# A change to a kernel

A Trainium2 kernel in raw Bass. Each change is traced through the code before it is run; then its result is given, and at the end why.

## The inputs

From the reference program:

~~~python
D_MODEL = 1024
BATCH = 1
SEQ = 512
DEPTH = 2
N_EVEN = (DEPTH + 1) // 2
N_ODD = DEPTH // 2
MLA_HEADS = 8
MLA_Q_RANK = 384
MLA_KV_RANK = 256
MLA_NOPE = 64
MLA_ROPE = 32
MLA_V = 64
MLA_QK = MLA_NOPE + MLA_ROPE
Q_BLOCK = 128
RET_HEADS = 8
RET_DK = 64
RET_DV = 64
RET_CHUNK = 128
RET_DECAY_BASE = 5.0
GLA_HEADS = 4
GLA_DK = 128
GLA_DV = 256
GLA_GATE_RANK = 16
GLA_TAU = 16.0
GLA_CHUNK = 64
D_FF = 2816
CONV_W = 3
ROPE_THETA = 10000.0
EPS = 1e-6
EVEN_SPLIT = (MLA_Q_RANK, MLA_KV_RANK, MLA_ROPE,
              RET_HEADS * RET_DK, RET_HEADS * RET_DK, RET_HEADS * RET_DV, RET_HEADS * RET_DV)
EVEN_IN = MLA_Q_RANK + MLA_KV_RANK + MLA_ROPE + 2 * RET_HEADS * RET_DK + 2 * RET_HEADS * RET_DV
EVEN_OUT = MLA_HEADS * MLA_V + RET_HEADS * RET_DV
ODD_SPLIT = (GLA_HEADS * GLA_DK, GLA_HEADS * GLA_DK, GLA_HEADS * GLA_DV, GLA_HEADS * GLA_DV,
             GLA_GATE_RANK, GLA_GATE_RANK)
ODD_OUT = GLA_HEADS * GLA_DV
D_MIX = D_MODEL
FOX_HEADS = 8
N_GROUPS = 4
def setup_inputs(seed=0):
    out = dict(first_inputs(seed))
    for name, value in second_inputs(seed + 1).items():
        if name != "x":
            out[name + "_2"] = value
    return out
def setup_inputs(seed=0):
    import zlib
    import numpy as np
    out = dict(_drawn_inputs(seed))
    spreads = {}
    factors = {'mla_q_norm': 8.0,
     'mla_kv_norm': 8.0,
     'mla_q_head_norm': 8.0,
     'mla_k_head_norm': 8.0,
     'ret_out_norm': 13.175,
     'gla_b_gate_fwd': 2.996,
     'gla_b_gate_bwd': 3.142,
     'gla_out_norm': 12.255,
     'ffn_conv_b': 2.75,
     's5_a_re_2': 64.0,
     's5_a_im_2': 31.928,
     's5_log_dt_2': 36.304,
     's5_b_re_2': 45.888,
     's5_b_im_2': 49.872,
     's5_c_re_2': 48.296,
     's5_c_im_2': 51.496,
     's5_b_glu_2': 200.0,
     'mlstm_conv_b_2': 48.455,
     'mlstm_i_bias_2': 64.0,
     'moe_b_group_2': 27.109,
     'moe_b_expert_2': 27.149,
     'ffn_norm': 4.205}
    for name, (base, spread) in spreads.items():
        noise = np.random.default_rng([zlib.crc32(name.encode()), seed]).standard_normal(out[name].shape)
        drawn = base * np.exp(spread * noise) if base else spread * noise
        out[name] = jnp.asarray(drawn.astype(out[name].dtype))
    for name, factor in factors.items():
        out[name] = (out[name] * factor).astype(out[name].dtype)
    return out
~~~

## The kernel

This version passes the check below. Parts that the changes do not touch are left out, as marked.

~~~python
from contextlib import ExitStack
import numpy as np
import concourse.bass as bass
from concourse import mybir
ALU = mybir.AluOpType
ACT = mybir.ActivationFunctionType
F32 = mybir.dt.float32
F16 = mybir.dt.float16
U32 = mybir.dt.uint32
I32 = mybir.dt.int32
AX = mybir.AxisListType.X
MUL, ADD, SUB, MAX, MIN = ALU.mult, ALU.add, ALU.subtract, ALU.max, ALU.min
S = 512
D = 1024
KT = 8
FF = 22
# ... lines 17 to 28 left out
COL = {}
# ... lines 30 to 39 left out
    COL[_name] = (_n, _w)
    _n += _w
NCOL = _n
CST = {}
# ... lines 44 to 60 left out
CHUNKS = [(name, t, min(t + PER[name], nt), kt) for name, nt, kt in WEIGHTS for t in range(0, nt, PER[name])]
FIRST = {}
for _i, _c in enumerate(CHUNKS):
    FIRST.setdefault(_c[0], _i)
def place(name, t):
    return FIRST[name] + t // PER[name], t % PER[name]
class Sig:
    def __init__(self, sem):
        self.sem, self.n, self.at = sem, 0, {}
    def up(self, *event):
        self.n += 1
        self.at[event] = self.n
        return self.sem, 1
    def dma(self, *event):
        self.n += 16
        self.at[event] = self.n
        return self.sem, 16
    def mark(self, *event):
        self.at[event] = self.n
    def past(self, *event):
        return self.sem, self.at[event]
    def now(self):
        return self.sem, self.n
class Count(Sig):
    def past(self, *event):
        return self.sem, 0
# ... lines 87 to 94 left out
    def wait_ge(self, sem, value):
        if self.seen.get(id(sem), 0) < value:
            self.seen[id(sem)] = value
            self.e.wait_ge(sem, value)
class Parts:
    def __init__(self, hi, lo, inv, sig, tag, inv_at, hi_sig=None):
        self.hi, self.lo, self.inv, self.sig, self.tag, self.inv_at = hi, lo, inv, sig, tag, inv_at
# ... lines 102 to 111 left out
        self.T = self.sb("T", [128, NT, S])
        self.AS = self.sb("AS", [128, 2 * KT, S], F16)
        self.raw = self.sb("raw", [128, 2, SLOT])
        self.WS = self.sb("WS", [128, 2, 2, SLOT], F16)
        self.junk = self.sb("junk", [128, 1024], F16)
        self.cols = self.sb("cols", [128, NCOL])
        self.csts = self.sb("csts", [128, NCST])
        self.small = self.sb("small", [128, 320])
        self.sc = self.sb("sc", [128, 96])
        self.wf = self.sb("wf", [128, 64])
        self.PS = ctx.enter_context(nc.psum_tensor("PB", [128, 8 * S], F32))
        self.PB = [self.PS[:, S * i:S * i + S] for i in range(8)]
# ... lines 124 to 127 left out
        self.as_hi = [self.AS[:, i, :] for i in range(KT)]
        self.as_lo = [self.AS[:, KT + i, :] for i in range(KT)]
# ... lines 130 to 134 left out
    def s(self, name):
        if name not in self.sigs:
            if name not in self.sems:
                self.sems[name] = self.ctx.enter_context(self.nc.semaphore(name))
            self.sigs[name] = self.kind(self.sems[name])
        return self.sigs[name]
# ... lines 141 to 143 left out
        for name, sig in old.items():
# ... lines 145 to 147 left out
    def col(self, name, i=0, p0=0, p1=128, n=1):
        a = COL[name][0] + i
        return self.cols[p0:p1, a:a + n]
    def cst(self, name, p=128, a=0, n=None):
        c, w = CST[name]
        n = w if n is None else n
        return self.csts[0:p, c + a:c + a + n]
    def flat(self, t0, t1, n, p=128):
        return self.T[0:p, t0:t1, :].rearrange("p a b -> p (a b)")[:, 0:n]
    def quarters(self, i):
        _, t0, t1, kt = CHUNKS[i]
        n, j = (t1 - t0) * kt * 32, i % 2
        raw = [self.raw[:, j, n * q:n * q + n] for q in range(4)]
        hi = [self.WS[:, j, 0, n * q:n * q + n] for q in range(4)]
        lo = [self.WS[:, j, 1, n * q:n * q + n] for q in range(4)]
        return n, raw, hi, lo
    def split_cols(self, i):
        c = 16 * (i % 2)
        return (self.sc[:, c + a:c + b] for a, b in ((0, 4), (4, 8), (8, 9), (9, 10), (10, 11), (11, 12)))
    def weights(self, i):
        _, t0, t1, kt = CHUNKS[i]
        return [self.WS[:, i % 2, h, 0:(t1 - t0) * kt * 128].rearrange("p (t k c) -> p t k c", t=t1 - t0, k=kt)
                for h in range(2)]
    def tile_scale(self, i):
        return self.sc[:, 32 + i % 4:33 + i % 4]
# ... lines 173 to 176 left out
        sig = self.s(f"dve_{stage}")
# ... lines 178 to 186 left out
def act_square(k, e, w, i, q):
    n, raw, _, _ = k.quarters(i)
    st, *_ = k.split_cols(i)
    w.wait_ge(*(k.s(f"raw{i % 2}").past(i) if i else k.s(f"first{q}").past("w")))
    w.wait_ge(*k.s("act_junk").now())
    e.activation(k.junk[:, 0:n], raw[q], ACT.Square, accum_out=st[:, q:q + 1]).then_inc(*k.s("act_junk").up("w", i, q))
def act_squares(k, e, w, i):
    if i < len(CHUNKS):
        for q in range(4):
            act_square(k, e, w, i, q)
def pool_sum(k, e, w, i):
    if i >= len(CHUNKS):
        return
    st, ar, *_ = k.split_cols(i)
    w.wait_ge(*k.s("act_junk").past("w", i, 3))
    e.partition_all_reduce(ar, st, 128, bass.bass_isa.ReduceOp.add).then_inc(*k.s("pool_split").up("sum", i))
def scale_of(e, w, sig, total, log2n, s, inv, tmp, *event):
    ti, si = tmp.bitcast(I32), s.bitcast(I32)
    e.tensor_scalar(ti, total.bitcast(I32), 23, None, ALU.logical_shift_right).then_inc(*sig.up("exponent", *event))
    w.wait_ge(*sig.now())
    e.tensor_scalar(ti, ti, -0.5, 130 + 63.5 + log2n / 2, MUL, ADD).then_inc(*sig.up("half", *event))
    w.wait_ge(*sig.now())
    e.tensor_scalar(si, ti, 23, None, ALU.logical_shift_left).then_inc(*sig.up("s", *event))
    w.wait_ge(*sig.now())
    e.reciprocal(inv, s).then_inc(*sig.up(*event))
def dve_scale(k, e, w, i):
    if i >= len(CHUNKS):
        return
    _, ar, tot, s, inv, tmp = k.split_cols(i)
    sig = k.s("dve_split")
    w.wait_ge(*k.s("pool_split").past("sum", i))
    e.tensor_reduce(tot, ar, AX, ADD).then_inc(*sig.up("total", i))
    w.wait_ge(*sig.now())
    scale_of(e, w, sig, tot, 19, s, inv, tmp, "scale", i)
def act_hi_quarter(k, e, w, i, q):
    _, raw, hi, _ = k.quarters(i)
    _, _, _, s, _, _ = k.split_cols(i)
    w.wait_ge(*k.s("dve_split").past("scale", i))
    if i >= 2:
        w.wait_ge(*k.s("pe_tile").past("chunk", i - 2))
    e.activation(hi[q], raw[q], ACT.Identity, scale=s).then_inc(*k.s("act_split").up("hi", i, q))
# ... lines 228 to 231 left out
def dve_lo_quarter(k, e, w, i, q):
    _, raw, hi, lo = k.quarters(i)
    _, _, _, s, _, _ = k.split_cols(i)
    w.wait_ge(*k.s("act_split").past("hi", i, q))
    e.scalar_tensor_tensor(lo[q], raw[q], s, hi[q], MUL, SUB).then_inc(*k.s("dve_split").up("lo", i, q))
# ... lines 237 to 253 left out
def pool_ahead(k, e, w, name, tiles):
    for t in tiles:
        i, q = place(name, t)
        if q == 0 and i + 1 not in SECONDS:
            pool_sum(k, e, w, i + 1)
    if 7 in tiles:
        pool_sum(k, e, w, second_after(name))
def dve_tile_scale(k, e, w, name, t, act):
    i, _ = place(name, t)
    _, _, _, _, inv, _ = k.split_cols(i)
    w.wait_ge(*act.inv_at)
    w.wait_ge(*k.s("dve_split").past("scale", i))
    e.tensor_tensor(k.tile_scale(i), inv, act.inv, MUL).then_inc(*k.s("dve_split").up("sc", i))
# ... lines 267 to 279 left out
def pe_tile(k, e, w, name, t, act, bank, first):
    i, q = place(name, t)
    kt = CHUNKS[i][3]
    wh, wl = k.weights(i)
    sig = k.s("pe_tile")
# ... lines 285 to 299 left out
def pe_pair(k, e, w, name, t, act, banks):
    i, q = place(name, t)
    kt, n = CHUNKS[i][3], CHUNKS[i][2] - CHUNKS[i][1]
    wh, wl = k.weights(i)
    sig = k.s("pe_tile")
# ... lines 305 to 320 left out
def pe_columns(k, e, w, name, t, act, bank):
    i, q = place(name, t)
    wh, wl = k.weights(i)
    sig = k.s("pe_tile")
# ... lines 325 to 327 left out
        for part, x in ((wh, act.hi), (wl, act.hi), (wh, act.lo)):
# ... lines 329 to 335 left out
def pe_rows(k, e, w, name, t0, q, act, bank, first):
    i, _ = place(name, t0)
    wh, wl = k.weights(i)
    sig = k.s("pe_tile")
# ... lines 340 to 352 left out
    for _ in range(n):
        e.matmul(out, k.cst("ones"), k.cst("ones"), start=True, stop=True, skip_group_check=True)
def act_evac(k, e, w, name, t, q=None):
    i, _ = place(name, t)
    w.wait_ge(*k.s("pe_tile").past(name, t, *(() if q is None else (q,))))
    w.wait_ge(*k.s("dve_split").past("sc", i))
    return k.tile_scale(i)
def act_rstd(k, e, w, out, src, n, eps, *event, sig):
    e.activation(out, src, ACT.Ln, scale=1.0 / n, bias=eps).then_inc(*sig.up("ln", *event))
    w.wait_ge(*sig.now())
    e.activation(out, out, ACT.Exp, scale=-0.5).then_inc(*sig.up(*event))
def act_root(e, x, n, eps, sig, *event):
    e.activation(x, x, ACT.Sqrt, scale=1.0 / n, bias=eps).then_inc(*sig.up("root", *event))
# ... lines 366 to 371 stand in the diff
    for i in range(KT):
# ... lines 373 to 379 stand in the diff
def dve_norm_lo(k, e, w, stage, tmp, i):
    v, a = k.s(f"dve_{stage}"), k.s(f"act_{stage}")
# ... lines 382 to 388 stand in the diff
    v, a = k.s(f"dve_{stage}"), k.s(f"act_{stage}")
    which = NORM_GAIN[stage]
# ... lines 391 to 397 stand in the diff
    sm = k.small
    w.wait_ge(*last)
    e.tensor_reduce(sm[:, 288:289], sm[:, 256:256 + n], AX, ADD).then_inc(*v.up("sum", tag))
    w.wait_ge(*g.past("total", tag))
    scale_of(e, w, v, sm[:, 289:290], log2n, k.sc[:, 40:41], k.sc[:, 41:42], sm[:, 290:291], "inv", tag)
def pool_total(k, e, w, stage, tag):
    v, g = k.s(f"dve_{stage}"), k.s(f"pool_{stage}")
    w.wait_ge(*v.past("sum", tag))
    e.partition_all_reduce(k.small[:, 289:290], k.small[:, 288:289], 128, bass.bass_isa.ReduceOp.add).then_inc(
        *g.up("total", tag))
def act_parts(k, e, w, stage, tag, tiles, hi):
    v, a = k.s(f"dve_{stage}"), k.s(f"act_{stage}")
    w.wait_ge(*v.past("inv", tag))
    for i, src in enumerate(tiles):
        e.activation(hi[i], src, ACT.Identity, scale=k.sc[:, 40:41]).then_inc(*a.up("hi", tag, i))
# ... lines 413 to 415 left out
    for i, src in enumerate(tiles):
        w.wait_ge(*a.past("hi", tag, i))
        e.scalar_tensor_tensor(lo[i], src, k.sc[:, 40:41], hi[i], MUL, SUB).then_inc(*v.up("lo", tag, i))
# ... lines 419 to 424 left out
def pe_out(k, e, w, stage, name, act, then, free, tile=pe_tile, warm=0):
# ... lines 426 to 434 left out
    if then in ("rms", "mean"):
        src = sums_at(k, then)
# ... lines 437 to 444 left out
def act_out(k, e, w, stage, name, then, made=0):
# ... lines 446 to 459 left out
def dve_added(k, e, w, stage, then, t):
    v, a = k.s(f"dve_{stage}"), k.s(f"act_{stage}")
    i = t - 1
    if then in ("rms", "mean") and 1 <= i < ADDED:
        src = sums_at(k, then)
# ... lines 465 to 480 left out
        sc = act_evac(k, e, w, name, t)
# ... lines 482 to 489 left out
    e.activation(t1, t1, ACT.Exp, scale=-1.0).then_inc(*sig.up("exp", *event))
    w.wait_ge(*sig.now())
    e.activation(t1, t1, ACT.Ln, bias=1.0).then_inc(*sig.up(*event))
def setup_sp(k, e, w):
    ones = CST["ones"][0]
# ... lines 495 to 538 left out
        tmp = [k.t(i) for i in range(22, 30)]
        c64, s64 = k.t(30), k.t(31)
        lg = k.small[:, 32:48]
        flat, flatn, ri = k.flat(34, 36, 896), k.flat(36, 38, 896), k.flat(38, 40, 896).bitcast(I32)
# ... lines 543 to 545 left out
        st = [k.t(22 + i) for i in range(4)]
# ... lines 547 to 574 left out
def even0_pe(k, e, w):
    m, p, a, v, g = even0_tiles(k), k.s("pe_even0"), k.s("act_even0"), k.s("dve_even0"), k.s("pool_even0")
    PB = k.PB
# ... lines 578 to 658 left out
    def queries(j):
        if j >= 2:
            w.wait_ge(*v.past("qmul", j - 2))
        elif j == 0:
            w.wait_ge(*a.past("ret_out", 2))
            w.wait_ge(*a.past("k_rope"))
        else:
            w.wait_ge(*a.past("ret_out", 3))
            w.wait_ge(*a.past("ret_total", 3))
        for g in range(2):
            for c in range(3):
                x = e.matmul(PB[MLA_Q[j % 2][g]][:, 0:384].rearrange("p (h e) -> p h e", h=4), m.cq[c][:, 128 * j:128 * j + 128],
                             m.wq[:, 4 * g:4 * g + 4, c, :], start=c == 0, stop=c == 2)
            x.then_inc(*p.up("q", j, g))
    def turned(what, j):
# ... lines 674 to 689 left out
    def values(j):
        w.wait_ge(*v.past("qmul", 2 + j // 2))
        for c in range(2):
            x = e.matmul(PB[MLA_V[j]][:, :], m.ckv[c][:, 128 * j:128 * j + 128], m.wv[:, c, :], start=c == 0, stop=c == 1)
        x.then_inc(*p.up("v", j))
# ... lines 695 to 735 left out
    queries(0)
    turned("k", 0)
    queries(1)
# ... lines 739 to 746 stand in the diff
    turned("q", 1)
    values(1)
    for u in range(2):
        mscore(0, u)
    values(2)
    turned("q", 2)
    values(3)
# ... lines 754 to 769 left out
def even0_act(k, e, w):
    m, p, a, v, g = even0_tiles(k), k.s("pe_even0"), k.s("act_even0"), k.s("dve_even0"), k.s("pool_even0")
    PB, H = k.PB, k.h
# ... lines 773 to 778 left out
        e.activation(k.as_hi[i], m.h0[i], ACT.Identity, scale=k.sc[:, 64:65]).then_inc(*a.up("hi", "norm", i))
# ... lines 780 to 801 left out
        sc = act_evac(k, e, w, "w_in_even", t)
# ... lines 803 to 805 left out
        sc = act_evac(k, e, w, "w_in_even", 4, q)
# ... lines 807 to 812 left out
    for what, cos, sin in (("64", m.c64, m.s64), ("row", m.rcos, m.rsin)):
# ... lines 814 to 816 left out
        e.activation(cos, cos, ACT.Sin, scale=-1.0, bias=k.col("halfpi")).then_inc(*a.up("cos", what))
# ... lines 818 to 820 left out
        sc = act_evac(k, e, w, "w_in_even", t)
# ... lines 822 to 832 left out
        sc = act_evac(k, e, w, "w_in_even", t)
# ... lines 834 to 858 left out
            w.wait_ge(*k.s("pe_tile").past("w_in_even", 21))
# ... lines 860 to 868 left out
        e.activation(m.rows[j][:, 0:512], PB[j][:, :], ACT.Square).then_inc(*a.up("ksq", j))
    def query_squares(j):
        w.wait_ge(*p.past("kT", j, 1))
# ... lines 872 to 880 stand in the diff
        w.wait_ge(*p.past(what + "T", j, g))
        w.wait_ge(*v.past("mla_cols"))
        e.activation(k.T[0:96, t0:t0 + 4, 128 * j:128 * j + 128], heads(PB[2 * (j % 2) + g][0:96, :], 4), ACT.Identity,
                     scale=m.kcol if what == "k" else m.qcol).then_inc(*a.up(what + "T", j, g))
    def values(j):
        w.wait_ge(*p.past("v", j))
        e.activation(m.v[j], PB[MLA_V[j]][:, :], ACT.Copy).then_inc(*a.up("v", j))
# ... lines 888 to 900 left out
    def attended(t):
        w.wait_ge(*p.past("value", 4 * t + 3))
        act_square_sum(k, e, w, t, PB[2 + t % 2][:, :], "even0", "mix", t)
# ... lines 904 to 909 left out
    act_root(e, m.kss, 96, k.col("eps6"), a, "k")
    ret_total(3)
# ... lines 912 to 926 stand in the diff
    for u in range(2):
        prob(0, u)
    turned("q", 3, 0)
# ... lines 930 to 965 left out
def even0_dve(k, e, w):
    m, p, a, v, g = even0_tiles(k), k.s("pe_even0"), k.s("act_even0"), k.s("dve_even0"), k.s("pool_even0")
    PB, H = k.PB, k.h
# ... lines 969 to 974 left out
        e.scalar_tensor_tensor(k.as_lo[i], m.h0[i], k.sc[:, 64:65], k.as_hi[i], MUL, SUB).then_inc(*v.up("lo", "norm", i))
    for i in range(1, KT, 2):
        w.wait_ge(*k.s(f"x_half{i // 4}").past("x"))
        e.tensor_tensor(m.sq8[i], k.x[i], k.x[i], MUL).then_inc(*v.up("square", i))
# ... lines 979 to 1029 left out
    for out, name, scale, rest in ((m.qcol, "qhn", -MLA_SCALE, -MLA_SCALE), (m.kcol, "khn", 1.0, 1.0)):
# ... lines 1031 to 1122 left out
    def queries(j):
# ... lines 1124 to 1142 left out
    def turned(j):
        w.wait_ge(*p.past("qT", j, 1))
        e.tensor_scalar(k.T[0:96, 38:42, 128 * j:128 * j + 128], heads(PB[2 * (j % 2) + 1][0:96, :], 4), m.qcol, None, MUL).then_inc(
            *v.up("qT", j, 1))
    def top(n, u):
# ... lines 1148 to 1150 left out
        e.tensor_reduce(m.low[u][n % 2], PB[MLA_SCORE[n % 2][u]][:, :], AX, MIN).then_inc(*v.up("top", n, u))
    def share(n, u):
        w.wait_ge(*a.past("prob", n, u))
        e.reciprocal(m.den[u][n % 2], m.den[u][n % 2]).then_inc(*v.up("inv", n, u))
        w.wait_ge(*v.now())
        e.tensor_scalar(m.prob[u][n % 3], m.prob[u][n % 3], m.den[u][n % 2], None, MUL).then_inc(*v.up("share", n, u))
    def mturn(n):
        w.wait_ge(*p.past("turn", n, 1))
# ... lines 1159 to 1168 stand in the diff
        top(0, u)
    turned(2)
    for u in range(2):
        top(1, u)
    turned(3)
# ... lines 1174 to 1199 left out
    w.wait_ge(*k.s("pe_tile").past("w_in_even", 21))
# ... lines 1201 to 1207 left out
def ffn_at(k, layer):
    class At:
        stage, before = f"ffn{layer}", ("even0", "odd0")[layer]
        up, down = f"w_up{layer}", f"w_down{layer}"
        tmp = [k.t(36 + i) for i in range(3)]
        hid = [k.t(3 + i) for i in range(FF)]
        cv = [k.t(25 + i) for i in range(3)]
        tap = [k.small[:, 6 * i:6 * i + 6].rearrange("p (j t) -> p j t", j=3) for i in range(2)]
        s, inv = (k.sc[:, 40:41], k.sc[:, 88:89]), (k.sc[:, 41:42], k.sc[:, 89:90])
        hi = [k.t(i).bitcast(F16)[:, 0:S] for i in range(FF)]
        lo = [k.t(i).bitcast(F16)[:, S:2 * S] for i in range(FF)]
        then = "sum" if layer else "rms"
    sig = k.s(f"dve_{At.stage}")
    At.parts = Parts(At.hi, At.lo, At.inv[0], sig, "hid", sig.past("inv", "hid", 0), k.s(f"act_ffn{layer}"))
    return At
EARLY = 16
EARLY_PARTS = {34: (0, 1), 35: (2,), 36: (3, 4), 37: (5,), 38: (6, 7), 39: (8, 9), 40: (10,), 41: (11, 12), 42: (13, 14), 43: (15,)}
# ... lines 1225 to 1230 left out
def s5_pe(k, e, w, t):
# ... lines 1232 to 1244 left out
    if t == S5_KERN:
        w.wait_ge(*v.past("s5_out", 3))
        w.wait_ge(*a.past("s5_turn", 0))
        for c in range(4):
            for z in range(2):
                for q in range(4):
                    st = 32 * (4 * c + q)
                    out = k.PB[4][32 * q:32 * q + 32, 128 * c:128 * c + 128].rearrange("p (j o) -> p j o", j=4)
                    x = e.matmul(out, z5.bb[z][:, st:st + 32], z5.out4[z][:, :, st:st + 32], start=z == 0, stop=z == 1,
                                 skip_group_check=True)
# ... lines 1255 to 1262 left out
        e.activation(z5.cs, z5.cs, ACT.Sin, scale=-1.0, bias=k.col("halfpi")).then_inc(*a.up("s5_cos"))
# ... lines 1264 to 1321 left out
def s5_dve(k, e, w, t):
# ... lines 1323 to 1373 left out
    if t == 5:
# ... lines 1375 to 1392 left out
        e.tensor_tensor(l4r, z5.t1, z5.t2, SUB).then_inc(*v.up("s5_lam", 4))
# ... lines 1394 to 1400 left out
def s5_pool(k, e, w):
    z5 = s5_at(k)
    w.wait_ge(*k.s("pe_odd0").past("total", 7))
    e.dma_start(z5.br, k.ins["s5_br"]).then_inc(*k.s("in_s5_b").dma("re"))
# ... lines 1405 to 1410 stand in the diff
    sp_ahead(k, e, w, m.down, range(8))
def ffn_pool(k, e, w, layer):
    m = ffn_at(k, layer)
# ... lines 1414 to 1419 stand in the diff
            pool_sum(k, e, w, place(m.down, 1)[0])
        w.wait_ge(*k.s(f"dve_{m.stage}").past("sum", "hid", g))
        e.partition_all_reduce(k.small[:, 289:290], k.small[:, 288:289], 128, bass.bass_isa.ReduceOp.add).then_inc(
            *k.s(f"pool_{m.stage}").up("total", "hid", g))
    pool_ahead(k, e, w, m.down, range(1, 8))
def ffn_pe(k, e, w, layer):
# ... lines 1426 to 1432 stand in the diff
            pe_pair(k, e, w, m.up, 0, act, [k.PB[j][:, :] for j in range(2)])
        elif t >= 2:
# ... lines 1435 to 1441 stand in the diff
            w.wait_ge(*v.past("s5_kern"))
    def down(k, e, w, name, t, act, bank, first):
        pe_down(k, e, w, name, t, act, bank, first, (v.past("conv", FF - 2), v.past("hid", FF - 2)))
    pe_out(k, e, w, m.stage, m.down, m.parts, m.then, free, down)
def pe_down(k, e, w, name, t, act, bank, first, read):
    i, _ = place(name, t)
    wh, wl = k.weights(i)
    sig, late = k.s("pe_tile"), k.PB[LATE_BANKS[t % 2]][:, :]
    w.wait_ge(*k.s("dve_split").past("lo", i, 3))
    for c in range(FF):
# ... lines 1452 to 1457 stand in the diff
        e.matmul(out, wl[:, 0, c, :], act.hi[c], start=False, stop=False)
        if first:
            w.wait_ge(*act.ready(c))
        x = e.matmul(out, wh[:, 0, c, :], act.lo[c], start=False, stop=c in (EARLY - 1, FF - 1))
        if c == EARLY - 1:
            x.then_inc(*sig.up(name, t, "early"))
    x.then_inc(*sig.up(name, t))
    sig.mark("chunk", i)
def ffn_act(k, e, w, layer):
# ... lines 1467 to 1471 left out
    w.wait_ge(*k.s(f"pe_{m.before}").past("total", 7))
# ... lines 1473 to 1477 left out
    def hi(i):
        g = int(i >= EARLY)
        w.wait_ge(*v.past("inv", "hid", g))
        if i >= 3:
            w.wait_ge(*v.past("lo", "hid", i - 3))
        e.activation(m.hi[i], m.hid[i], ACT.Identity, scale=m.s[g]).then_inc(*a.up("hi", "hid", i))
# ... lines 1484 to 1490 stand in the diff
        if t == 0:
            act_hi(k, e, w, n + 1)
        if t % 2 == 0:
            act_evac(k, e, w, m.up, t)
            w.wait_ge(*v.past("taps", t // 4))
            if i >= 3:
                w.wait_ge(*v.past("hid", i - 3))
            e.activation(c, k.PB[t % 4][:, :], ACT.Identity, scale=m.tap[(t // 4) % 2][:, 1, i % 2:i % 2 + 1],
                         bias=k.col(f"cb{layer}", i)).then_inc(*a.up("conv", i))
            if q == 0 and t:
# ... lines 1501 to 1525 stand in the diff
    for i in range(EARLY, FF):
        hi(i)
    for j in (2, 3):
        act_hi_quarter(k, e, w, second, j)
    e.preload_act_table_set(LN_EXP)
    act_out(k, e, w, m.stage, m.down, m.then, 1)
def ffn_dve(k, e, w, layer):
# ... lines 1533 to 1541 left out
    def total(g):
        a0, a1 = ((0, EARLY), (EARLY, FF))[g]
        w.wait_ge(*k.s("act_junk").past(m.stage, "hid", a1 - 1))
        if g:
# ... lines 1546 to 1557 stand in the diff
            dve_lo(k, e, w, place(m.up, t)[0] + 1)
        if t % 4 == 0:
            dve_tile_scale(k, e, w, m.up, t, act)
            src = k.cols[:, COL[f"cw{layer}"][0]:COL[f"cw{layer}"][0] + 3 * FF].rearrange("p (j t) -> p j t", j=3)
            w.wait_ge(*k.s("dve_split").past("sc", place(m.up, t)[0]))
            e.tensor_scalar(tap, src[:, :, i:i + 2], k.tile_scale(place(m.up, t)[0]), None, MUL).then_inc(*v.up("taps", t // 4))
            if t == 2 * EARLY:
                total(0)
# ... lines 1566 to 1569 left out
        if t % 2 == 0:
            w.wait_ge(*v.past("taps", t // 4))
            w.wait_ge(*a.past("conv", i))
            e.scalar_tensor_tensor(c[:, 1:S], b[:, 0:S - 1], tap[:, 0, i % 2:i % 2 + 1], c[:, 1:S], MUL, ADD).then_inc(
                *v.up("conv_left", i))
            w.wait_ge(*v.now())
            e.scalar_tensor_tensor(c[:, 0:S - 1], b[:, 1:S], tap[:, 2, i % 2:i % 2 + 1], c[:, 0:S - 1], MUL, ADD).then_inc(
                *v.up("conv", i))
        else:
            sc = act_evac(k, e, w, m.up, t)
            w.wait_ge(*a.past("gate", i))
            e.scalar_tensor_tensor(m.hid[i], b[:, :], sc, c, MUL, MUL).then_inc(*v.up("hid", i))
        if t % 4 == 1 and t > 1:
# ... lines 1583 to 1598 stand in the diff
    for i in range(EARLY, FF):
        lo(i)
    for j in (2, 3):
        dve_lo_quarter(k, e, w, second, j)
    dve_down(k, e, w, m)
def dve_down(k, e, w, m):
    v = k.s(f"dve_{m.stage}")
    for t in range(8):
# ... lines 1607 to 1611 left out
        _, _, _, _, inv, _ = k.split_cols(i)
# ... lines 1613 to 1615 left out
        w.wait_ge(*k.s("pe_tile").past(m.down, t, "early"))
        w.wait_ge(*k.s("dve_split").past("sc", i))
        e.scalar_tensor_tensor(out, k.PB[OUT_BANKS[t % 4]][:, :], k.tile_scale(i), out, MUL, ADD).then_inc(*v.up("early", t))
        w.wait_ge(*k.s("pe_tile").past(m.down, t))
# ... lines 1620 to 1623 left out
def odd0_at(k):
    class At:
        tmp = [k.t(36 + i) for i in range(3)]
# ... lines 1627 to 1634 left out
        at = [k.t(31), k.t(32)]
        qb = [[k.t(33), k.t(34)], [k.t(46), k.t(47)], [k.wide8[:, 0, :], k.wide8[:, 1, :]], [k.t(25), k.t(26)]]
        kc = [[k.t(35), k.t(36)], [k.t(48), k.t(49)], [k.wide8[:, 2, :], k.wide8[:, 3, :]], [k.t(27), k.t(28)]]
        chunk = [k.t(37), k.t(38)]
# ... lines 1639 to 1644 left out
        hi, lo = [x.bitcast(F16)[:, 0:S] for x in gr], [x.bitcast(F16)[:, S:2 * S] for x in gr]
    sig = k.s("dve_odd0")
    At.parts = Parts(At.hi, At.lo, k.sc[:, 41:42], sig, "mix", sig.past("inv", "mix"))
# ... lines 1648 to 1657 left out
    return k.PB[b[0 if q in (1, 2) else 1]][:, 256 * (q // 2):256 * (q // 2) + 256]
# ... lines 1659 to 1677 left out
def odd0_pe(k, e, w):
    m, p, a, v, g = odd0_at(k), k.s("pe_odd0"), k.s("act_odd0"), k.s("dve_odd0"), k.s("pool_odd0")
    PB = k.PB
    act = k.normed_parts("odd0", 2)
    def gate(h, s, d):
# ... lines 1683 to 1803 left out
        wh, wl = k.weights(i)
# ... lines 1805 to 1811 left out
            x.then_inc(*k.s("pe_tile").up("w_out_odd", t))
# ... lines 1813 to 1825 left out
    PB, H = k.PB, k.h
# ... lines 1827 to 1830 left out
        z, _, tb = gate_banks(h, s)
# ... lines 1832 to 1850 left out
                w.wait_ge(*k.s("pe_tile").past("w_odd_v", 15))
# ... lines 1852 to 1864 left out
        sc = act_evac(k, e, w, "w_odd_qk", t)
# ... lines 1866 to 2338 left out
    def gate(t):
        if t == 3:
            w.wait_ge(*a.past("glu_gate", 0))
        else:
            w.wait_ge(*v.past("y", 3))
            w.wait_ge(*a.past("prob", 7, 3))
        pe_tile(k, e, w, "w_glu", t, m.glu, PB[GLU_BANKS[t]][:, :], t == 0)
# ... lines 2346 to 2468 left out
    def hi(c):
        if c < 3:
            w.wait_ge(*p.past("observe", 3))
        elif c == 3:
            w.wait_ge(*k.s("pe_tile").past("w_glu", 3))
        else:
            w.wait_ge(*p.past("turn", 7, 3))
        w.wait_ge(*(v.past("glu", c - 4) if c >= 4 else a.past("back", c)))
        e.activation(m.hi[c], m.mix[c], ACT.Identity, scale=m.s[1]).then_inc(*a.up("hi", "mix", c))
# ... lines 2478 to 2631 left out
    def lo(c):
        w.wait_ge(*a.past("hi", "mix", c))
        e.scalar_tensor_tensor(m.lo[c], m.mix[c], m.s[1], m.hi[c], MUL, SUB).then_inc(*v.up("lo", "mix", c))
# ... lines 2635 to 2687 left out
FIRST_TURN = ((0, 0), (0, 1), (1, 0), (1, 1), (5, 0), (5, 1), (6, 0), (3, 0))
# ... lines 2689 to 3253 left out
    def turned(b, n):
        w.wait_ge(*p.past("turn_hid", b))
        if b >= 2:
            w.wait_ge(*p.past("down", b - 2))
        e.tensor_copy(m.hT[b % 2][:, 0:n], PB[4][:, 0:n]).then_inc(*v.up("hT", b))
# ... lines 3259 to 3313 left out
    def total(q):
        w.wait_ge(*p.past("own", q))
        w.wait_ge(*v.past("weigh", q, 1))
        e.scalar_tensor_tensor(m.z[q], m.blocks[q], 1.0, m.y[2 * q], MUL, ADD, accum_out=m.mu[:, q:q + 1]).then_inc(
            *v.up("sum", q))
# ... lines 3319 to 3580 left out
    def square(h):
        w.wait_ge(*v.past("head", h))
        act_square_sum(k, e, w, h, k.h[h], "odd1", "mix", h)
# ... lines 3584 to 3998 left out
~~~

## The check

Each version is built for the chip and then run in the instruction-level simulator with its race detector on. The run must end, and the outputs must be finite and agree with the reference within bounds. A version can fail by a data race, a semaphore race, a deadlock, NaN or inf, wrong values, a read of memory that it has not written, or a refusal by the build. The simulator fills memory that was never written with NaN and refuses most reads of bytes that still belong to an earlier tile. The race detector takes semaphore waits and drains, with what follows from them, as order. Queue order serves between TensorE's matmuls and transposes, except in the row-tile case below; on another engine it does not order a compute instruction's write after an earlier compute instruction's read, whatever the distance. It also counts as data races, when nothing orders them, two engines on one PSUM bank and 32-partition quadrant, reads included; two matmuls from different row tiles of one tiling mode into one bank and quadrant; and two Pool instructions in which different Q7 cores both read or both write the same 16 partitions, the cores being counted from each operand's start partition. A wait on an engine's compute instruction covers its earlier compute instructions. Most reads of SBUF or PSUM bytes last written under another tensor's name are refused, padding included.

## Change 1, to the kernel above

~~~diff
--- before.py
+++ after.py
@@ -366,6 +366,8 @@
 def act_square_sum(k, e, w, i, a, *event):
     w.wait_ge(*k.s("act_junk").now())
     e.activation(k.junk[:, 0:S], a, ACT.Square, accum_out=k.small[:, 256 + i:257 + i]).then_inc(*k.s("act_junk").up(*event))
+def norm_tile(k, stage, tmp, i):
+    return k.h[i] if stage == "ffn0" else tmp[i % 2]
 def dve_norm(k, e, w, stage, name, tmp):
     v, a = k.s(f"dve_{stage}"), k.s(f"act_{stage}")
     w.wait_ge(*a.past("rstd", "norm"))
@@ -373,7 +375,7 @@
         if i >= 2:
             w.wait_ge(*a.past("hi", "norm", i - 2))
             w.wait_ge(*v.past("lo", "norm", i - 2))
-        e.scalar_tensor_tensor(tmp[i % 2], k.x[i], k.col(name, i), tmp[2], MUL, MUL).then_inc(*v.up("h", "norm", i))
+        e.scalar_tensor_tensor(norm_tile(k, stage, tmp, i), k.x[i], k.col(name, i), tmp[2], MUL, MUL).then_inc(*v.up("h", "norm", i))
         if i >= 1:
             dve_norm_lo(k, e, w, stage, tmp, i - 1)
     dve_norm_lo(k, e, w, stage, tmp, KT - 1)
@@ -382,7 +384,7 @@
     which = NORM_GAIN[stage]
     w.wait_ge(*v.past("h", "norm", i))
     w.wait_ge(*a.past("hi", "norm", i))
-    e.scalar_tensor_tensor(k.as_lo[i], tmp[i % 2], k.sc[:, 64 + which:65 + which], k.as_hi[i], MUL, SUB).then_inc(
+    e.scalar_tensor_tensor(k.as_lo[i], norm_tile(k, stage, tmp, i), k.sc[:, 64 + which:65 + which], k.as_hi[i], MUL, SUB).then_inc(
         *v.up("lo", "norm", i))
 NORM_GAIN = {"even0": 0, "ffn0": 1, "odd0": 2, "ffn1": 3}
 def act_norm(k, e, w, stage, tmp):
@@ -391,7 +393,7 @@
     w.wait_ge(*k.s("dve_setup").past("gain"))
     for i in range(KT):
         w.wait_ge(*v.past("h", "norm", i))
-        e.activation(k.as_hi[i], tmp[i % 2], ACT.Identity, scale=k.sc[:, 64 + which:65 + which]).then_inc(
+        e.activation(k.as_hi[i], norm_tile(k, stage, tmp, i), ACT.Identity, scale=k.sc[:, 64 + which:65 + which]).then_inc(
             *a.up("hi", "norm", i))
 def dve_scale_from(k, e, w, stage, tag, n, log2n, last):
     v, g = k.s(f"dve_{stage}"), k.s(f"pool_{stage}")
@@ -739,8 +741,8 @@
     turned("k", 1)
     queries(2)
     turned("k", 2)
+    queries(3)
     turned("q", 0)
-    queries(3)
     turned("k", 3)
     w.wait_ge(*k.s("in_wv").past("wv"))
     values(0)
@@ -872,9 +874,13 @@
         for g in range(2):
             w.wait_ge(*p.past("q", j, g))
             e.activation(m.rows[j][:, 384 * g:384 * g + 384], PB[MLA_Q[j % 2][g]][:, 0:384], ACT.Square).then_inc(*a.up("qsq", j))
+        if j == 3:
+            values(0)
+            turned("q", 1, 0)
         w.wait_ge(*v.past("qss", j))
         act_root(e, m.qss[:, 8 * j:8 * j + 8], 96, k.col("eps6"), a, "q", j)
         if j == 3:
+            values(1)
             e.preload_act_table_set(LN_EXP)
     def turned(what, j, g):
         t0 = (0 if what == "k" else 34) + 4 * g
@@ -912,15 +918,11 @@
     for j in range(3):
         turned("k", j, 0)
         turned("k", j, 1)
-        if j == 2:
-            turned("q", 0, 0)
         query_squares(j)
+    turned("q", 0, 0)
     turned("k", 3, 0)
     turned("k", 3, 1)
     query_squares(3)
-    values(0)
-    turned("q", 1, 0)
-    values(1)
     values(2)
     turned("q", 2, 0)
     values(3)
@@ -1159,10 +1161,9 @@
         if n >= 2:
             w.wait_ge(*p.past("value", n - 2))
         e.tensor_copy(m.probT[1][n % 2], PB[1][:, :]).then_inc(*v.up("turn", n))
-    queries(0)
-    queries(1)
+    for j in range(3):
+        queries(j)
     turned(0)
-    queries(2)
     turned(1)
     queries(3)
     for u in range(2):
@@ -1405,6 +1406,143 @@
     e.dma_start(z5.bi, k.ins["s5_bi"]).then_inc(*k.s("in_s5_b").dma("im"))
     e.dma_start(z5.out[0][0], k.ins["s5_cr"]).then_inc(*k.s("in_s5_c").dma("re"))
     e.dma_start(z5.out[1][0], k.ins["s5_ci"]).then_inc(*k.s("in_s5_c").dma("im"))
+SEVEN_FROM = 3
+UPS = FF // 2
+def seven_at(k):
+    class At:
+        n0 = FIRST["w_up0"]
+        h = k.T[:, 42:50, :]
+        a11, a21, a12, a22 = h[:, 0:4, 0:256], h[:, 0:4, 256:512], h[:, 4:8, 0:256], h[:, 4:8, 256:512]
+        s_hi, s_lo = (k.flat(a, a + 4, 2048).bitcast(F16).rearrange("p (s c t) -> p s c t", s=4, c=4) for a in (28, 32))
+        s3 = k.flat(39, 41, 1024).rearrange("p (c t) -> p c t", c=4)
+        sums = [a21, a11, s3, a12]
+        t32 = k.flat(38, 42, 2048)
+        t_hi, t_lo = ([k.flat(a + 4 * j, a + 4 * j + 2, 1024).bitcast(F16) for j in range(2)] for a in (42, 44))
+        up = k.flat(36, 38, 1024).rearrange("p (c t) -> p c t", c=4)
+        total, weight = k.PB[3][:, 0:1], k.PB[1][:, 0:4]
+        P1, P6, P2 = k.PB[4][:, 0:256], k.PB[4][:, 256:512], k.PB[5][:, 0:256]
+        P75, P5, P43 = k.PB[6][:, :], k.PB[6][:, 256:512], k.PB[7][:, :]
+        P7, P4, P3 = k.PB[6][:, 0:256], k.PB[7][:, 0:256], k.PB[7][:, 256:512]
+    return At
+def seven_spare(k, n):
+    own, other = k.WS[:, n % 2, :, 3072:3584].bitcast(F32), k.WS[:, 1 - n % 2, :, 3072:3584].bitcast(F32)
+    return own[:, 0, :], own[:, 1, :], other
+def is_seven(n):
+    return FIRST["w_up0"] + SEVEN_FROM <= n < FIRST["w_up0"] + UPS
+def seven_parts(k, n):
+    z = seven_at(k)
+    j = n % 2
+    raw, hi, lo = k.raw[:, j, :], k.WS[:, j, 0, :], k.WS[:, j, 1, :]
+    return {1: (raw[:, 1024:2048], hi[:, 1024:2048], lo[:, 1024:2048]), "b": (raw[:, 3584:4096], hi[:, 3584:4096], lo[:, 3584:4096]),
+            "t": (z.t32, z.t_hi[j], z.t_lo[j])}
+def act_seven_hi(k, e, w, n, what):
+    _, _, _, s, _, _ = k.split_cols(n)
+    src, hi, _ = seven_parts(k, n)[what]
+    w.wait_ge(*k.s("dve_split").past("scale", n))
+    w.wait_ge(*k.s("pe_tile").past("chunk", n - 2))
+    if what == "t":
+        w.wait_ge(*k.s("pool_ffn0").past("t", n))
+        w.wait_ge(*k.s("dve_ffn0").past("s_lo", 3))
+    e.activation(hi, src, ACT.Identity, scale=s).then_inc(*k.s("act_split").up("hi", n, what))
+def dve_seven_lo(k, e, w, n, what):
+    _, _, _, s, _, _ = k.split_cols(n)
+    src, hi, lo = seven_parts(k, n)[what]
+    w.wait_ge(*k.s("act_split").past("hi", n, what))
+    e.scalar_tensor_tensor(lo, src, s, hi, MUL, SUB).then_inc(*k.s("dve_split").up("lo", n, what))
+    if what == "t":
+        k.s("dve_split").mark("lo", n, 3)
+def pool_seven(k, e, w, n):
+    z, g = seven_at(k), k.s("pool_ffn0")
+    raw, t = k.raw[:, n % 2, :], z.t32
+    by2 = raw.rearrange("p (a b) -> p a b", a=2)
+    w.wait_ge(*k.s(f"raw{n % 2}").past(n))
+    if is_seven(n - 1):
+        w.wait_ge(*k.s("dve_split").past("lo", n - 1, "t"))
+    else:
+        w.wait_ge(*k.s("dve_ffn0").past("s_lo", 3))
+    e.tensor_tensor(t[:, 0:1024].rearrange("p (a b) -> p a b", a=2), raw[:, 3072:4096].rearrange("p (a b) -> p a b", a=2),
+                    by2[:, :, 1024:1536], SUB).then_inc(*g.up("t13", n))
+    w.wait_ge(*g.now())
+    e.tensor_tensor(t[:, 1024:1536], raw[:, 3584:4096], t[:, 0:512], SUB).then_inc(*g.up("t2", n))
+    w.wait_ge(*g.now())
+    e.tensor_tensor(t[:, 1536:2048], raw[:, 1536:2048], t[:, 1024:1536], SUB).then_inc(*g.up("t", n))
+def dve_seven_scale(k, e, w, n):
+    z = seven_at(k)
+    _, _, tot, s, inv, tmp = k.split_cols(n)
+    sig = k.s("dve_split")
+    w.wait_ge(*k.s("pe_ffn0").past("sum", n))
+    e.tensor_reduce(tot, z.weight, AX, ADD).then_inc(*sig.up("total", n))
+    w.wait_ge(*sig.now())
+    scale_of(e, w, sig, tot, 19, s, inv, tmp, "scale", n)
+def pe_seven(k, e, w, i, act):
+    z, p, v, sig = seven_at(k), k.s("pe_ffn0"), k.s("dve_ffn0"), k.s("pe_tile")
+    n, name = z.n0 + i, "w_up0"
+    j = n % 2
+    for q in (0, 2):
+        t = 4 * i + q
+        w.wait_ge(*v.past("conv", t // 2 - 2))
+        pe_tile(k, e, w, name, t, act, k.PB[q][:, :], False)
+    w.wait_ge(*k.s("act_junk").past("w", n + 1, 3))
+    if i == SEVEN_FROM:
+        w.wait_ge(*v.past("hid", 2 * i - 2))
+    else:
+        w.wait_ge(*k.s("dve_split").past("total", n))
+    st, *_ = k.split_cols(n + 1)
+    e.matmul(z.weight, k.cst("ones"), st, start=True, stop=True).then_inc(*p.up("sum", n + 1))
+    if i == EARLY // 2:
+        w.wait_ge(*v.past("sum", "hid", 0))
+        e.matmul(z.total, k.cst("ones"), k.small[:, 288:289], start=True, stop=True).then_inc(*p.up("total", "hid", 0))
+    wh, wl = k.weights(n)
+    th, tl = (x[j].rearrange("p (s c m) -> p s c m", s=4, c=4) for x in (z.t_hi, z.t_lo))
+    own_hi, own_lo = ([x[c][:, 0:256] for c in range(KT)] for x in (act.hi, act.lo))
+    end_hi, end_lo = ([x[c][:, 256:512] for c in range(KT)] for x in (act.hi, act.lo))
+    def product(out, w_hi, w_lo, a_hi, a_lo, what, *needs):
+        for part in needs:
+            w.wait_ge(*k.s("dve_split").past("lo", n, part))
+        for c in range(4):
+            e.matmul(out, w_hi[c], a_hi[c], start=c == 0, stop=False, skip_group_check=True)
+            e.matmul(out, w_lo[c], a_hi[c], start=False, stop=False, skip_group_check=True)
+            x = e.matmul(out, w_hi[c], a_lo[c], start=False, stop=c == 3, skip_group_check=True)
+        x.then_inc(*sig.up(name, 4 * i + 1, what))
+    def four(a, *at):
+        return [a[:, at[0], at[1] + c, :] if len(at) == 2 else a[:, at[0], c, :] for c in range(4)]
+    if i > SEVEN_FROM:
+        w.wait_ge(*v.past("up", i - 1))
+    product(z.P1, four(wh, 1, 0), four(wl, 1, 0), own_hi[0:4], own_lo[0:4], "P1", 1)
+    product(z.P6, four(th, 2), four(tl, 2), four(z.s_hi, 1), four(z.s_lo, 1), "P6", "t")
+    product(z.P2, four(wh, 1, 4), four(wl, 1, 4), own_hi[4:8], own_lo[4:8], "P2")
+    product(z.P7, four(th, 1), four(tl, 1), four(z.s_hi, 2), four(z.s_lo, 2), "P7")
+    product(z.P5, four(th, 0), four(tl, 0), four(z.s_hi, 0), four(z.s_lo, 0), "P5")
+    product(z.P4, four(th, 3), four(tl, 3), end_hi[4:8], end_lo[4:8], "P4")
+    product(z.P3, four(wh, 3, 4), four(wl, 3, 4), four(z.s_hi, 3), four(z.s_lo, 3), "P3", "b")
+    sig.mark("chunk", n)
+def act_seven(k, e, w, i):
+    z, a, v = seven_at(k), k.s("act_ffn0"), k.s("dve_ffn0")
+    n = z.n0 + i
+    w.wait_ge(*k.s("pe_tile").past("w_up0", 4 * i + 1, "P6"))
+    w.wait_ge(*k.s("dve_split").past("sc", n))
+    if i > SEVEN_FROM:
+        w.wait_ge(*v.past("up", i - 1))
+    e.activation(seven_spare(k, n)[0], z.P1, ACT.Identity, scale=k.tile_scale(n)).then_inc(*a.up("p1", i))
+def dve_seven(k, e, w, i):
+    z, a, v, pe = seven_at(k), k.s("act_ffn0"), k.s("dve_ffn0"), k.s("pe_tile")
+    n = z.n0 + i
+    p1, u2, u34 = seven_spare(k, n)
+    sc = k.tile_scale(n)
+    two = lambda x: x.rearrange("p (a b) -> p a b", a=2)
+    w.wait_ge(*a.past("p1", i))
+    e.scalar_tensor_tensor(u2, z.P6, sc, p1, MUL, ADD).then_inc(*v.up("u2", i))
+    w.wait_ge(*pe.past("w_up0", 4 * i + 1, "P2"))
+    e.scalar_tensor_tensor(z.up[:, 0, :], z.P2, sc, p1, MUL, ADD).then_inc(*v.up("c11", i))
+    w.wait_ge(*pe.past("w_up0", 4 * i + 1, "P5"))
+    w.wait_ge(*v.past("u2", i))
+    e.scalar_tensor_tensor(u34, two(z.P75), sc, u2.unsqueeze(1).to_broadcast([128, 2, 256]), MUL, ADD).then_inc(*v.up("u34", i))
+    w.wait_ge(*v.now())
+    e.scalar_tensor_tensor(z.up[:, 3, :], z.P5, sc, u34[:, 0, :], MUL, ADD).then_inc(*v.up("c22", i))
+    w.wait_ge(*pe.past("w_up0", 4 * i + 1, "P3"))
+    e.scalar_tensor_tensor(z.up[:, 1:3, :], two(z.P43), sc, u34, MUL, ADD).then_inc(*v.up("up", i))
+SUMS_AT, SUM_ORDER = (5, 6, 7, 8), (2, 0, 1, 3)
+SEVEN_EARLY = {8: range(0, 4), 9: range(4, 10), 10: range(10, 16)}
 def ffn_sp(k, e, w, layer):
     m = ffn_at(k, layer)
     sp_ahead(k, e, w, m.up, range(2 * FF))
@@ -1414,6 +1552,13 @@
     if layer:
         e.dma_start(k.wf[:, :], k.ins["w_fox_f"]).then_inc(*k.s("in_fox_f").dma("w"))
         s5_pool(k, e, w)
+    if layer == 0:
+        pool_ahead(k, e, w, m.up, range(4 * SEVEN_FROM))
+        for i in range(SEVEN_FROM, UPS):
+            pool_seven(k, e, w, FIRST[m.up] + i)
+        pool_sum(k, e, w, place(m.down, 1)[0])
+        pool_ahead(k, e, w, m.down, range(1, 8))
+        return
     for g, tiles in enumerate((range(2 * EARLY), range(2 * EARLY, 2 * FF))):
         pool_ahead(k, e, w, m.up, tiles)
         if g:
@@ -1426,7 +1571,7 @@
     m = ffn_at(k, layer)
     v = k.s(f"dve_{m.stage}")
     act = k.normed_parts(m.stage, 2 * layer + 1)
-    for t in range(2 * FF):
+    for t in range(2 * FF if layer else 4 * SEVEN_FROM):
         if t >= 4:
             w.wait_ge(*v.past("hid" if t % 2 else "conv", t // 2 - 2))
         if t == 0:
@@ -1435,7 +1580,12 @@
             pe_tile(k, e, w, m.up, t, act, k.PB[t % 4][:, :], False)
         if layer:
             s5_pe(k, e, w, t)
+    if not layer:
+        for i in range(SEVEN_FROM, UPS):
+            pe_seven(k, e, w, i, act)
     def free(bank):
+        if not layer:
+            w.wait_ge(*v.past("up", UPS - 1))
         if layer:
             w.wait_ge(*k.s("act_ffn1").past("s5_turn", 0))
             w.wait_ge(*v.past("s5_turn", 0))
@@ -1452,6 +1602,10 @@
         out = bank if c < EARLY else late
         if first:
             w.wait_ge(*act.hi_ready(c))
+        if c == EARLY // 2 and (name, t) == ("w_down0", 0):
+            w.wait_ge(*act.sig.past("sum", "hid", 1))
+            e.matmul(seven_at(k).total, k.cst("ones"), k.small[:, 288:289], start=True, stop=True).then_inc(
+                *k.s("pe_ffn0").up("total", "hid", 1))
         if c == EARLY:
             w.wait_ge(*(act.sig.past("out", t - 2) if t >= 2 else read[t]))
         e.matmul(out, wh[:, 0, c, :], act.hi[c], start=c in (0, EARLY), stop=False)
@@ -1484,7 +1638,19 @@
     def gate(i):
         w.wait_ge(*v.past("conv", i))
         e.activation(m.cv[i % 3], m.cv[i % 3], ACT.Silu).then_inc(*a.up("gate", i))
-    for t in range(2 * FF):
+    def conv(i, bank):
+        w.wait_ge(*v.past("taps", i // 2))
+        if i >= 3:
+            w.wait_ge(*v.past("hid", i - 3))
+        e.activation(m.cv[i % 3], bank, ACT.Identity, scale=m.tap[(i // 2) % 2][:, 1, i % 2:i % 2 + 1],
+                     bias=k.col(f"cb{layer}", i)).then_inc(*a.up("conv", i))
+    def square(i):
+        w.wait_ge(*v.past("hid", i))
+        act_square_sum(k, e, w, i, m.hid[i], m.stage, "hid", i)
+    def hi_quarter(n, q):
+        if not is_seven(n) or q % 2 == 0:
+            act_hi_quarter(k, e, w, n, q)
+    for t in range(2 * FF if layer else 4 * SEVEN_FROM):
         i = t // 2
         c = m.cv[i % 3]
         n, q = place(m.up, t)
@@ -1501,25 +1667,58 @@
                 act_square(k, e, w, n + 1, 0)
                 act_square(k, e, w, n + 1, 1)
             if q == 2 and t > 2:
-                act_hi_quarter(k, e, w, n + 1, 2)
+                hi_quarter(n + 1, 2)
             gate(i)
             if q == 0 and t:
                 act_square(k, e, w, n + 1, 2)
                 act_square(k, e, w, n + 1, 3)
             if q == 2 and t > 2:
-                act_hi_quarter(k, e, w, n + 1, 3)
+                hi_quarter(n + 1, 3)
         else:
             if t == 2 * FF - 1:
                 act_squares(k, e, w, n + 2)
             w.wait_ge(*v.past("hid", i))
             act_square_sum(k, e, w, i, m.hid[i], m.stage, "hid", i)
             if q == 1 and t > 1:
-                act_hi_quarter(k, e, w, n + 1, 0)
-                act_hi_quarter(k, e, w, n + 1, 1)
+                hi_quarter(n + 1, 0)
+                hi_quarter(n + 1, 1)
         if layer:
             s5_act(k, e, w, t)
+        elif t in SUMS_AT:
+            s, z = SUMS_AT.index(t), seven_at(k)
+            w.wait_ge(*v.past("s", s))
+            e.activation(z.s_hi[:, SUM_ORDER[s], :, :], z.sums[SUM_ORDER[s]], ACT.Identity, scale=k.sc[:, 65:66]).then_inc(
+                *a.up("s_hi", s))
         for i in EARLY_PARTS.get(t, ()):
             hi(i)
+    if not layer:
+        for i in range(SEVEN_FROM, UPS):
+            n = FIRST[m.up] + i
+            for part in (1, "t", "b"):
+                act_seven_hi(k, e, w, n, part)
+            act_square(k, e, w, n + 1, 0)
+            act_square(k, e, w, n + 1, 1)
+            act_evac(k, e, w, m.up, 4 * i)
+            conv(2 * i, k.PB[0][:, :])
+            act_square(k, e, w, n + 1, 2)
+            act_square(k, e, w, n + 1, 3)
+            gate(2 * i)
+            if i > SEVEN_FROM:
+                square(2 * i - 2)
+                square(2 * i - 1)
+            act_evac(k, e, w, m.up, 4 * i + 2)
+            conv(2 * i + 1, k.PB[2][:, :])
+            hi_quarter(n + 1, 0)
+            gate(2 * i + 1)
+            hi_quarter(n + 1, 2)
+            act_seven(k, e, w, i)
+            hi_quarter(n + 1, 1) if not is_seven(n + 1) else None
+            hi_quarter(n + 1, 3) if not is_seven(n + 1) else None
+            for x in SEVEN_EARLY.get(i, ()):
+                hi(x)
+        square(FF - 2)
+        square(FF - 1)
+        act_squares(k, e, w, place(m.down, 1)[0])
     second = place(m.down, 1)[0]
     for j in (0, 1):
         act_hi_quarter(k, e, w, second, j)
@@ -1546,12 +1745,44 @@
             w.wait_ge(*v.past("inv", "hid", 0))
         e.tensor_reduce(k.small[:, 288:289], k.small[:, 256 + a0:256 + a1], AX, ADD).then_inc(*v.up("sum", "hid", g))
     def scale(g):
-        w.wait_ge(*k.s(f"pool_{m.stage}").past("total", "hid", g))
+        if layer == 0:
+            w.wait_ge(*k.s("pe_ffn0").past("total", "hid", g))
+            e.tensor_copy(k.small[:, 289:290], seven_at(k).total).then_inc(*v.up("total", "hid", g))
+            w.wait_ge(*v.now())
+        else:
+            w.wait_ge(*k.s(f"pool_{m.stage}").past("total", "hid", g))
         scale_of(e, w, v, k.small[:, 289:290], 20, m.s[g], m.inv[g], k.small[:, 290:291], "inv", "hid", g)
     def lo(i):
         w.wait_ge(*a.past("hi", "hid", i))
         e.scalar_tensor_tensor(m.lo[i], m.hid[i], m.s[int(i >= EARLY)], m.hi[i], MUL, SUB).then_inc(*v.up("lo", "hid", i))
-    for t in range(2 * FF):
+    def lo_quarter(n, q):
+        if not is_seven(n) or q % 2 == 0:
+            dve_lo_quarter(k, e, w, n, q)
+    def taps(i):
+        n = FIRST[m.up] + i
+        dve_tile_scale(k, e, w, m.up, 4 * i, act)
+        src = k.cols[:, COL[f"cw{layer}"][0]:COL[f"cw{layer}"][0] + 3 * FF].rearrange("p (j t) -> p j t", j=3)
+        w.wait_ge(*k.s("dve_split").past("sc", n))
+        e.tensor_scalar(m.tap[i % 2], src[:, :, 2 * i:2 * i + 2], k.tile_scale(n), None, MUL).then_inc(*v.up("taps", i))
+    def conv(i, b):
+        c, tap = m.cv[i % 3], m.tap[(i // 2) % 2]
+        w.wait_ge(*v.past("taps", i // 2))
+        w.wait_ge(*a.past("conv", i))
+        e.scalar_tensor_tensor(c[:, 1:S], b[:, 0:S - 1], tap[:, 0, i % 2:i % 2 + 1], c[:, 1:S], MUL, ADD).then_inc(
+            *v.up("conv_left", i))
+        w.wait_ge(*v.now())
+        e.scalar_tensor_tensor(c[:, 0:S - 1], b[:, 1:S], tap[:, 2, i % 2:i % 2 + 1], c[:, 0:S - 1], MUL, ADD).then_inc(
+            *v.up("conv", i))
+    def hids(i):
+        z = seven_at(k)
+        dve_seven(k, e, w, i)
+        for j in range(2):
+            x = 2 * i + j
+            w.wait_ge(*v.now())
+            w.wait_ge(*a.past("gate", x))
+            e.tensor_tensor(m.hid[x], z.up[:, 2 * j:2 * j + 2, :].rearrange("p c t -> p (c t)"), m.cv[x % 3], MUL).then_inc(
+                *v.up("hid", x))
+    for t in range(2 * FF if layer else 4 * SEVEN_FROM):
         i, b = t // 2, k.PB[t % 4]
         c, tap = m.cv[i % 3], m.tap[(t // 4) % 2]
         if t == 0:
@@ -1583,16 +1814,56 @@
             dve_scale(k, e, w, place(m.up, t)[0] + 1)
         if t % 4 in (1, 2) and t > 2:
             for j in range(2):
-                dve_lo_quarter(k, e, w, place(m.up, t)[0] + 1, 2 * (t % 4 - 1) + j)
+                lo_quarter(place(m.up, t)[0] + 1, 2 * (t % 4 - 1) + j)
         if layer:
             s5_dve(k, e, w, t)
+        else:
+            z = seven_at(k)
+            if t in SUMS_AT:
+                s = SUMS_AT.index(t)
+                a0, op, a1 = ((z.a11, SUB, z.a21), (z.a21, ADD, z.a22), (z.a21, SUB, z.a11), (z.a12, SUB, z.a11))[s]
+                if s:
+                    w.wait_ge(*v.past("s", s - 1))
+                w.wait_ge(*v.past("lo", "norm", KT - 1))
+                e.tensor_tensor(z.sums[SUM_ORDER[s]], a0, a1, op).then_inc(*v.up("s", s))
+            if t - 1 in SUMS_AT:
+                s = SUMS_AT.index(t - 1)
+                w.wait_ge(*a.past("s_hi", s))
+                e.scalar_tensor_tensor(z.s_lo[:, SUM_ORDER[s], :, :], z.sums[SUM_ORDER[s]], k.sc[:, 65:66],
+                                       z.s_hi[:, SUM_ORDER[s], :, :], MUL, SUB).then_inc(*v.up("s_lo", s))
         for i in EARLY_PARTS.get(t - 1, ()):
             lo(i)
-    total(1)
     second = place(m.down, 1)[0]
-    dve_scale(k, e, w, second)
-    for i in EARLY_PARTS[2 * FF - 1]:
-        lo(i)
+    if not layer:
+        for i in range(SEVEN_FROM, UPS):
+            n = FIRST[m.up] + i
+            if i > SEVEN_FROM:
+                hids(i - 1)
+            for part in (1, "t", "b"):
+                dve_seven_lo(k, e, w, n, part)
+            k.s("dve_split").mark("lo", n, 3)
+            taps(i)
+            conv(2 * i, k.PB[0])
+            for x in SEVEN_EARLY.get(i - 1, ()):
+                lo(x)
+            if i == EARLY // 2:
+                total(0)
+            dve_seven_scale(k, e, w, n + 1)
+            if i == EARLY // 2:
+                scale(0)
+            conv(2 * i + 1, k.PB[2])
+            for q in ((0, 2) if is_seven(n + 1) else range(4)):
+                dve_lo_quarter(k, e, w, n + 1, q)
+        hids(UPS - 1)
+        for x in SEVEN_EARLY[UPS - 1]:
+            lo(x)
+        total(1)
+        dve_scale(k, e, w, second)
+    else:
+        total(1)
+        dve_scale(k, e, w, second)
+        for i in EARLY_PARTS[2 * FF - 1]:
+            lo(i)
     scale(1)
     for j in (0, 1):
         dve_lo_quarter(k, e, w, second, j)
~~~

### Trace

1. Hunks in order.
- `norm_tile`, `dve_norm`, `dve_norm_lo`, `act_norm`: for ffn0 the normed tile goes to `k.h[i]` instead of `tmp[i % 2]`.
- even0 PE: `queries(3)` moves ahead of `turned("q", 0)`.
- even0 ACT: `values(0)`, `turned("q", 1, 0)` and `values(1)` move into `query_squares(3)`, and `turned("q", 0, 0)` moves after `query_squares(2)`.
- even0 DVE: queries 0, 1, 2 run first, then `turned(0)`, `turned(1)`, `queries(3)`.
- New helpers: a seven-product scheme for up tiles 1 and 3 of w_up0 chunks 3 to 10. It uses T28..T49, spare bytes WS 3072:3584 and banks 1 and 3 to 7.
- `ffn_pool`: layer 0 forms the T blocks instead of the totals.
- `ffn_pe`, `pe_down`: `pe_seven`, plus column-sum matmuls into PB[1] and PB[3].
- `ffn_act`, `ffn_dve`: the common loop stops at t=12 for layer 0, then per-chunk loops i=3..10. `SEVEN_EARLY` schedules the early hid parts.

2. Does the even0 reorder block? ACT reaches `w.wait_ge(*v.past("qss", 3))` after `values(0)` and `turned("q", 1, 0)`. DVE makes qss 3 in `queries(3)`, after `turned(1)`, which needs PE qT 1. On PE, `values(0)` waits `qmul` 2, and DVE has done queries 2 by then. The waits inside `turned` on PE are left out. The printed lines show no cycle.

3. Is the algebra right? With by2 = (2, 2048), t[0:512] = B12−B11 = T1 and t[512:1024] = B22−B12 = T3. Then t[1024:1536] = B22−T1 = T2, and t[1536:2048] = B21−T2 = −T4. The sums, in the order (2, 0, 1, 3), give S3 = A11−A21, S1 = A21+A22, S2 = S1−A11 and S4 = A12−S2. On the output side C11 = P1+P2, U3 = U2+P7, U4 = U2+P5, C22 = U3+P5, C21 = U3+(−P4) and C12 = U4+P3. `z.up` slices 0,1 feed hid 2i and slices 2,3 feed hid 2i+1. The values agree.

4. Do the PSUM banks collide? Bank 4 holds P1 and P6. ACT reads P1 only after waiting on "P6", DVE reads P6 after `a.past("p1", i)`, and the next P1 waits `up` i−1. The PSUM page of the Trainium skill says a starting matmul clears written-bits and not data, so P6's start leaves P1's finished sum intact. Banks 6 and 7 are read after P5 and P3 respectively. Bank 1 at i=3 waits hid 4, which read tile t=9. These close.

5. Do the spare bytes clash? u34 of chunk n−1 occupies the own spare of chunk n. `act_seven` waits `v.past("up", i - 1)` before writing p1 there. A w_down0 chunk, if it holds one tile, is 22·128 = 2816 columns, below 3072; `PER` is left out. No clash shows.

6. Are the h tiles free when the T parts overwrite T42..T49? `act_seven_hi` waits `s_lo` 3, made at t=9. Pool's t32 over s3 waits the same event. Closed, provided `k.h` is T42..T49, whose lines are left out.

7. Can the per-chunk loops of ACT and DVE progress? First trip i=3: ACT needs scale 3 (common loop), Pool t 3 and chunk n−2, all earlier. DVE's `dve_seven_lo` follows ACT's hi. `dve_seven_scale(4)` needs PE sum 4, which needs ACT squares of chunk 4, issued before ACT's gate(6). `gate(6)` needs DVE conv 6, issued before the scale. Trip 3 runs.

8. Middle trip i=8. DVE: `hids(7)`, the lo parts, taps, conv(16), `total(0)`, the scale of n+1, `scale(0)`, conv(17), quarters. `total(0)` needs ACT square(15), issued at ACT trip 8 after gate(16). PE's total matmul follows sum n+1, and DVE asks for them in that order. So inv 0 is produced and trip 8 completes on DVE.

9. End of ACT trip 8: `for x in SEVEN_EARLY.get(i, ()): hi(x)` with `8: range(0, 4)`, so hi(0), hi(1), hi(2), hi(3). The body has `if i >= 3: w.wait_ge(*v.past("lo", "hid", i - 3))`. Thus hi(3) waits for lo(0). Where is lo(0) issued on DVE? In the common loop, `EARLY_PARTS.get(t - 1)` has keys from 34 and t stops at 11, so not there. In the per-chunk loop it is `for x in SEVEN_EARLY.get(i - 1, ()): lo(x)`, so at DVE trip i=9.

10. What precedes lo(0) in DVE trip 9? `hids(8)` can run: p1 8 came from `act_seven` at ACT trip 8, before hi(3), and gates 16 and 17 also came before. Next is `for part in (1, "t", "b"): dve_seven_lo(k, e, w, n, part)` for chunk index 9, whose first line waits `k.s("act_split").past("hi", n, 1)`. That increment is made by `act_seven_hi(k, e, w, n, 1)`, which stands at the head of ACT trip 9, behind hi(3) in the same ACT stream. conv(18) on DVE likewise needs ACT trip 9.

11. Could the wait be met some other way? The value of ("lo", "hid", 0) in `dve_ffn0` is a position in the DVE count. It lies after hids(8), taps 9, conv_left 18 and conv 18, so no earlier increment reaches it. `wait_ge` skips only values already waited for. ACT is a strict FIFO per the Trainium skill's TensorE page, so trip 9's hi cannot pass hi(3). The cycle is closed: ACT hi(3) → DVE lo(0) → DVE lo("1" of chunk 9) → ACT hi(1 of chunk 9) → behind hi(3).

12. Remaining places. `pe_down` puts total 1 in PB[3] while OUT_BANKS[0] may be accumulating; OUT_BANKS is left out, and the point comes after the hang. The bitcast of the strided WS slice is even in length and 4-byte aligned, and no printed line refuses it.

13. Weighing: the algebra, banks and spare bytes hold as far as the lines show. The circular wait at chunk 8 to 9 is certain on every schedule and comes before the down projection. The forecast is a deadlock, with ACT held at hi(3) and DVE at the low part of chunk 9.

Verdict before the run: it deadlocks (chance of passing: 3 in 100).

### Result

The version deadlocked.

~~~text
DeadlockException: Deadlock detected!
simulate(): machine quiescent with 30 timeline(s) still parked — deadlock:
  core 0 I-100: parked on SemWait { wait: SyncWait { sync_type: semaphore, id: 112, ant_name: Some("dve_split"), wait_mode: sem_ge_imm, wait_value: Some(186), wait_reg: None }, receive_overhead_ns: 0 }
  core 0 I-12480: parked on SemWait { wait: SyncWait { sync_type: semaphore, id: 114, ant_name: Some("dve_ffn0"), wait_mode: sem_ge_imm, wait_value: Some(127), wait_reg: None }, receive_overhead_ns: 8 }
  core 0 I-16295: parked on SemWait { wait: SyncWait { sync_type: semaphore, id: 188, ant_name: Some("act_split"), wait_mode: sem_ge_imm, wait_value: Some(77), wait_reg: None }, receive_overhead_ns: 7 }
[cut]
~~~

## Trying a fix

Steps 9 to 11 found it: `dve_ffn0` 127 is `lo(0)`, awaited by `hi(3)`; `act_split` 77 fits the awaited chunk 9 "hi" behind `hi(3)`. The low parts must precede `dve_seven_lo`; after `hids(i - 1)`, every "hi" they need is reachable.

~~~diff
--- before.py
+++ after.py
@@ -1840,4 +1840,6 @@
             if i > SEVEN_FROM:
                 hids(i - 1)
+            for x in SEVEN_EARLY.get(i - 1, ()):
+                lo(x)
             for part in (1, "t", "b"):
                 dve_seven_lo(k, e, w, n, part)
@@ -1845,6 +1847,4 @@
             taps(i)
             conv(2 * i, k.PB[0])
-            for x in SEVEN_EARLY.get(i - 1, ()):
-                lo(x)
             if i == EARLY // 2:
                 total(0)
~~~

At trip 9 `lo(0)` now needs only `hi(0)`, so `hi(3)` is released before ACT trip 9. At trip 10 `lo(4)` likewise releases `hi(7)`, and the tail already places its low parts before `total(1)`. No increment is added or lost. The main risk is a fault that the deadlock hid, above all the second total in PB[3] during the down projection, since OUT_BANKS and LATE_BANKS are left out. Chance of passing: 77 in 100.

The patched version passed the check.

The run confirms that moving the low parts up ends the hang; the patched version was not run on a chip. The patch cures the fault and keeps every part of the change. In the forecast, "`lo(0)` now needs only `hi(0)`" is too narrow: `hids(8)` still stands before it. It gives up running `dve_seven_lo`, `taps` and `conv(2 * i, k.PB[0])` ahead of these parts. The end of DVE's trip `i`, untried here, would also serve.

## Why change 1 failed

The rule is in the code's waits: through `i - 3`, a batch of more than three high parts needs low parts of its own batch, so DVE has to reach them before any wait on ACT's next trip. Before the change, `EARLY_PARTS` gave at most two parts per tile and the low parts lagged one tile. Since the skill's TensorE page gives ACT and DVE strict FIFO queues, a chip would hang too (not run).

The trace in hindsight. The forecast of a deadlock was right, and steps 9 to 11 decided it; they hold.

Steps 2, 5, 6 and 12 rest partly on left-out lines: the even0 PE waits, `PER`, the place of `k.h`, and `OUT_BANKS`. The patched version keeps all of that code, the total in PB[3] included, so within the check those doubts are settled.

To carry over. When work moves into a new batch table, take every wait with an index lag, here `i - 3`, and check that the other engine issues the awaited item before it waits on anything behind the waiter; a batch of four is longer than a lag of three.
